# A change to a kernel

A Trainium2 kernel in Tile. Each change is traced through the code before it is run; then its result is given, and at the end why.

## The inputs

From the reference program:

~~~python
D_MODEL = 1024
BATCH = 1
SEQ = 1024
DEPTH = 1
HEAD_DIM = 64
N_GROUPS_MIX = 4
GROUP_WIDTH = D_MODEL // N_GROUPS_MIX
N_SB_HEADS = GROUP_WIDTH // HEAD_DIM
N_SWA_HEADS = GROUP_WIDTH // HEAD_DIM
N_SWA_KV_HEADS = 2
N_FOX_HEADS = GROUP_WIDTH // HEAD_DIM
SSM_CH_PER_GROUP = 16
N_SSM_GROUPS = GROUP_WIDTH // SSM_CH_PER_GROUP
SSM_STATE = 64
WINDOW = 128
Q_BLOCK = 128
REL_BUCKETS = 32
REL_MAX_DIST = 128
D_FF = 4 * D_MODEL
NORM_EPS = 1e-6
DT_MIN = 1e-3
DT_MAX = 1e-1
N_ADA = 6
IN_SIZES = (GROUP_WIDTH, GROUP_WIDTH, GROUP_WIDTH,
            N_SWA_HEADS * HEAD_DIM, N_SWA_KV_HEADS * HEAD_DIM, N_SWA_KV_HEADS * HEAD_DIM,
            GROUP_WIDTH, GROUP_WIDTH, GROUP_WIDTH, N_FOX_HEADS,
            GROUP_WIDTH)
IN_WIDTH = sum(IN_SIZES)
STRICT_LOWER = np.tril(np.ones((Q_BLOCK, Q_BLOCK), dtype=bool), -1)
LOWER_INCL = np.tril(np.ones((Q_BLOCK, Q_BLOCK), dtype=bool), 0)
SUFFIX = np.tril(np.ones((Q_BLOCK, Q_BLOCK), dtype=np.float32), -1)
~~~

The reference program's inputs, by name, type and shape:

~~~text
x: float32 [1, 1024, 1024]
c: float32 [1, 1024]
w_ada: float32 [1, 1024, 6144]
b_ada: float32 [1, 6144]
norm1_gain: float32 [1, 1024]
norm2_gain: float32 [1, 1024]
w_in: float32 [1, 1024, 2308]
rel_bias: float32 [32, 4]
sinks: float32 [1, 4]
forget_bias: float32 [1, 4]
lam_re: float32 [1, 16, 64]
lam_im: float32 [1, 16, 64]
log_dt: float32 [1, 16]
ssm_b_re: float32 [1, 16, 64, 16]
ssm_b_im: float32 [1, 16, 64, 16]
ssm_c_re: float32 [1, 16, 16, 64]
ssm_c_im: float32 [1, 16, 16, 64]
ssm_d: float32 [1, 16, 16]
w_glu: float32 [1, 256, 256]
b_glu: float32 [1, 256]
out_gain: float32 [1, 1024]
w_out: float32 [1, 1024, 1024]
w_mlp_in: float32 [1, 1024, 4096]
w_mlp_out: float32 [1, 4096, 1024]
final_gain: float32 [1024]
~~~

## The kernel

This version passes the check below. Parts that the changes do not touch are left out, as marked.

~~~python
import math
from contextlib import ExitStack, nullcontext
import concourse.bass as bass
import concourse.tile as tile
from concourse import mybir
from concourse.masks import make_identity
from concourse._compat import with_exitstack
F32 = mybir.dt.float32
F32R = mybir.dt.float32r
BF16 = mybir.dt.bfloat16
I32 = mybir.dt.int32
AF = mybir.ActivationFunctionType
ALU = mybir.AluOpType
AX = mybir.AxisListType
PSUM = bass.MemoryType.PSUM
DRAM = bass.MemoryType.DRAM
P = 128
S = 1024
D = 1024
KT = D // P
NT = S // P
HD = 64
DFF = 4096
EPS = 1e-6
NEG = -1e30
SB_Q, SB_K, SB_V, SW_Q, SW_K, SW_V, FX_Q, FX_K, FX_V, FX_F, SSM_U = (
    0, 256, 512, 768, 1024, 1152, 1280, 1536, 1792, 2048, 2052)
@with_exitstack
def tile_trunk(ctx: ExitStack, tc: tile.TileContext, a: dict, out: bass.AP):
    nc = tc.nc
    V, A, G, T, SY = nc.vector, nc.scalar, nc.gpsimd, nc.tensor, nc.sync
    A.preload_act_table_set("natural_log_exp_and_others")
    const = ctx.enter_context(tc.tile_pool(name="const", bufs=1))
    dram = ctx.enter_context(tc.tile_pool(name="dram", bufs=1, space=DRAM))
    QD = [dram.tile([P, 3, S], F32, name=f"qd{i}") for i in range(6)]
    KD = [dram.tile([P, 2, S], F32, name=f"kd{i}") for i in range(5)]
    OD = [dram.tile([256, 256], F32, name=f"od{j}") for j in range(4)]
    UD = dram.tile([256, 8, P], F32, name="ud")
    YD = dram.tile([P, 16, P], F32, name="yd")
    RD = dram.tile([4, 384], F32, name="rd")
    MD = [dram.tile([1, D], F32, name=f"md{j}") for j in range(6)]
    FD = dram.tile([4, S], F32, name="fd")
    XD = [dram.tile([256, D], F32, name=f"xd{j}") for j in range(4)]
    HH = [dram.tile([P, 7, 512], F32, name=f"hh{i}") for i in range(16)]
    ident = const.tile([P, P], F32, name="ident")
    make_identity(nc, ident)
    identb = const.tile([P, P], BF16, name="identb")
    V.tensor_copy(identb, ident)
    ones = const.tile([P, P], F32, name="ones")
    V.memset(ones, 1.0)
    zero = const.tile([P, P], F32, name="zero")
    V.memset(zero, 0.0)
    tri = const.tile([P, P], F32, name="tri")
    G.affine_select(out=tri, in_=ones, pattern=[[1, P]], compare_op=ALU.is_ge,
                    fill=0.0, base=0, channel_multiplier=-1)
    mask_sb = const.tile([P, P], BF16, name="mask_sb")
    mask_fx = const.tile([P, P], BF16, name="mask_fx")
    cols = const.tile([P, 96], F32, name="cols")
    h1s = const.tile([P, KT], F32, name="h1s")
    h1b = const.tile([P, KT], F32, name="h1b")
    h2s = const.tile([P, KT], F32, name="h2s")
    h2b = const.tile([P, KT], F32, name="h2b")
    cact = const.tile([P, KT], F32, name="cact")
    nsink = const.tile([P, 4], F32, name="nsink")
    fbias = const.tile([P, 4], F32, name="fbias")
    fpre = const.tile([P, 4, NT], F32, name="fpre")
    ogc = cols[:, 16:24]
    bgc = cols[:, 32:34]
    w_in = a["w_in"][0]
    def rsqrt_mean(pool, ss, n, width, tag, bufs=2):
        v = pool.tile([P, width], F32, name=f"{tag}v", tag=f"{tag}v", bufs=bufs)
        r = pool.tile([P, width], F32, name=f"{tag}r", tag=f"{tag}r", bufs=bufs)
        t = pool.tile([P, width], F32, name=f"{tag}t", tag=f"{tag}t", bufs=bufs)
        V.tensor_scalar(v, ss, 1.0 / n, EPS, op0=ALU.mult, op1=ALU.add)
        A.activation(r, v, AF.Ln)
        A.activation(r, r, AF.Exp, scale=-0.5)
        V.tensor_tensor(t, r, r, op=ALU.mult)
        V.tensor_tensor(t, t, v, op=ALU.mult)
        V.tensor_scalar(t, t, -0.5, 1.5, op0=ALU.mult, op1=ALU.add)
        V.tensor_tensor(r, r, t, op=ALU.mult)
        return r
    def norm_rows(pool, xt, sq, tag):
        ss = pool.tile([P, 1], F32, tag=f"{tag}ss", name="ss", bufs=2)
        A.activation(sq, xt, AF.Square, accum_out=ss)
        return rsqrt_mean(pool, ss, D, 1, tag)
    WB, WA, XB, XQ = 5, 7, 4, 1
    RW, RC, LA, WS, FIRST, EB = 2, 6, 4, 2, 2, 4
    LB, RH = 2, 8
    EL = 2
    MS = [5, 5, 5, 1]
    RC2 = max(MS) + LB + 1
    MARK = (1, 3)
    SWU, SWN, QB, KB = 12, 2, 6, 4
    NZ, TP, S4, NW, NWT = 2, 2, 8, 4, 2
    keep = tc.alloc_tile_pool(name="keep", bufs=1)
    psm = tc.alloc_tile_pool(name="psm", bufs=1, space=PSUM)
    ps1 = tc.alloc_tile_pool(name="ps1", bufs=1, space=PSUM)
    wst = tc.alloc_tile_pool(name="wst", bufs=1, side="right")
    ev = tc.alloc_tile_pool(name="ev", bufs=1, side="right")
    hT = [[ev.tile([P, KT, 512], F32R, name=f"hT_{nm}") for nm in ("hi", "lo")]]
    ev1 = tc.alloc_tile_pool(name="ev1", bufs=1, side="right")
    xtp = tc.alloc_tile_pool(name="xtp", bufs=1, side="right")
    last = None
    def then(out, in_):
        nonlocal last
        with tc.issue_after(last) if last else nullcontext():
            last = SY.dma_start(out=out, in_=in_).ins
    early = tc.alloc_tile_pool(name="early", bufs=1)
    r8 = lambda x: x.rearrange("(k p) -> k p", p=P)
    crow = early.tile([8, P], F32, name="crow")
    then(out=crow, in_=r8(a["c"][0]))
    xr = a["x"][0].rearrange("(t p) d -> t p d", p=P)
    def load_rows(ts):
        xs = []
        for t in ts:
            xt = early.tile([P, D], F32, tag="x", bufs=XB, name="xt")
            then(out=xt, in_=xr[t])
            xs.append(xt)
        return xs
    x0 = load_rows(range(4))
    rows = early.tile([P, P], F32, name="rows")
    V.memset(rows, 0.0)
    then(out=rows[0:8, :], in_=r8(a["norm1_gain"][0]))
    then(out=rows[34:50, :], in_=r8(a["b_ada"][0, 0:2 * D]))
    then(out=rows[8:16, :], in_=r8(a["norm2_gain"][0]))
    then(out=rows[16:24, :], in_=r8(a["out_gain"][0]))
    then(out=rows[32:34, :], in_=r8(a["b_glu"][0]))
    then(out=rows[64:72, :], in_=a["lam_re"][0].rearrange("(t g) p -> t (g p)", g=2))
    then(out=rows[72:80, :], in_=a["lam_im"][0].rearrange("(t g) p -> t (g p)", g=2))
    tps = ps1.tile([P, 512], F32, tag="tp", bufs=TP, name="tps")
    T.transpose(tps[:, 0:8], crow, ident[0:8, 0:8])
    sg = early.tile([P, KT], F32, name="sg")
    ccol = early.tile([P, KT], F32, name="ccol")
    V.tensor_copy(ccol, tps[:, 0:8])
    A.activation(sg, ccol, AF.Exp, scale=-1.0)
    V.tensor_scalar(sg, sg, 1.0, None, op0=ALU.add)
    V.reciprocal(sg, sg)
    V.tensor_tensor(cact, sg, ccol, op=ALU.mult)
    cact32 = early.tile([P, KT, 32], F32, name="cact32")
    V.tensor_copy(cact32, cact[:, :, None].to_broadcast([P, KT, 32]))
    mtmp = early.tile([P, P], F32, tag="mtmp", name="mtmp")
    G.affine_select(out=mtmp, in_=zero, pattern=[[-1, P]], compare_op=ALU.is_gt,
                    fill=NEG, base=0, channel_multiplier=1)
    V.tensor_copy(mask_sb, mtmp)
    mtmp2 = early.tile([P, P], F32, tag="mtmp", name="mtmp2")
    G.affine_select(out=mtmp2, in_=zero, pattern=[[-1, P]], compare_op=ALU.is_ge,
                    fill=NEG, base=0, channel_multiplier=1)
    V.tensor_copy(mask_fx, mtmp2)
    tps = ps1.tile([P, 512], F32, tag="tp", bufs=TP, name="tps")
    T.transpose(tps[:, 0:96], rows[0:96, :], ident[0:96, 0:96])
    V.tensor_copy(cols, tps[:, 0:96])
    def load_w(src, c0, n, act=False, pool=wst, tag="w", eng=V, ks=range(0, KT, 2), dma=SY.dma_start):
        parts = []
        for k in ks:
            raw = wst.tile([P, 2, 260], F32, tag="raw", bufs=2, name="raw")
            dma(out=raw[:, :, 0:n], in_=src[k * P:k * P + 256, c0:c0 + n].rearrange("(k p) c -> p k c", p=P))
            c, m = (260, WB) if pool is wst else (256, 4)
            h = pool.tile([P, 2, c], F32R, tag=f"{tag}h", bufs=m, name="wh")
            l = pool.tile([P, 2, c], F32R, tag=f"{tag}l", bufs=m, name="wl")
            (A.copy if act else V.tensor_copy)(h[:, :, 0:n], raw[:, :, 0:n])
            eng.tensor_tensor(l[:, :, 0:n], raw[:, :, 0:n], h[:, :, 0:n], op=ALU.subtract)
            parts += [(h[:, x], l[:, x]) for x in range(2)]
        return parts
    def turn(pst, tag, xs, f):
        ps = pst.tile([P, 4, P], F32, tag=tag, bufs=NZ if tag == "z" else 2, name="ps")
        for t in range(4):
            T.transpose(ps[:, t, :], xs[t][:, f * P:(f + 1) * P], ident)
        return ps.rearrange("p t k -> p (t k)")
    def modulate(pool, src, f, sc, bi, dst_hi, dst_lo, eng):
        h32 = pool.tile([P, 512], F32, tag="o", bufs=2, name="h32")
        V.tensor_scalar(h32, src, sc[:, f:f + 1], bi[:, f:f + 1], op0=ALU.mult, op1=ALU.add)
        A.activation(dst_hi, src, AF.Identity, bias=bi[:, f:f + 1], scale=sc[:, f:f + 1])
        eng.tensor_tensor(dst_lo, h32, dst_hi, op=ALU.subtract)
    def norm(xs):
        for x in xs:
            sq = ev.tile([P, D], F32, tag="e", bufs=2, name="sq")
            r = norm_rows(early, x, sq, "n1")
            V.tensor_scalar(x, x, r[:, 0:1], None, op0=ALU.mult)
    def shift_scale(n):
        ps = ps1.tile([P, 512], F32, tag="pv", bufs=1, name="ps")
        for k in range(KT):
            wa = early.tile([P, 2, 256], F32, tag="wa", bufs=WA, name="wa")
# ... lines 183 to 187 left out
        row = early.tile([P, P], F32, tag="row", bufs=2, name="row")
        A.copy(row, ps[:, 0:P])
        ps = ps1.tile([P, P], F32, tag="z", bufs=NZ, name="ps")
# ... lines 191 to 198 left out
    xT = xtp.tile([P, KT, 512], F32, name="xT")
# ... lines 200 to 212 left out
    prep = tc.alloc_tile_pool(name="prep", bufs=1, side="right")
    hT.append([ev1.tile([P, KT, 512], F32R, name=f"hT1_{nm}") for nm in ("hi", "lo")])
    for f in range(KT):
        modulate(early, turn(ps1, "z", x1, f), f, h1s, h1b, hT[1][0][:, f], hT[1][1][:, f], G if f % 2 else V)
    def mm3(ps, w, x, first, last, more=False):
        (wh, wl), (xh, xl) = w, x
        T.matmul(ps, wh, xh, start=first, skip_group_check=more, stop=False)
        T.matmul(ps, wh, xl, start=False, skip_group_check=more, stop=False)
        T.matmul(ps, wl, xh, start=False, skip_group_check=more, stop=last)
    def fm_unit(c0, evac, nb=2, w=None, act=False, halves=(0, 1), bank=None):
        w = w or load_w(w_in, c0, nb * P, act)
        for half in halves:
            for b in range(nb):
                ps = bank(b) if bank else psm.tile([P, 512], F32, tag="mm", bufs=2, name="ps")
                bs = slice(b * P, (b + 1) * P)
                for k in range(KT):
                    mm3(ps, (w[k][0][:, bs], w[k][1][:, bs]), (hT[half][0][:, k], hT[half][1][:, k]),
                        k == 0, k == KT - 1)
                evac(b, half, ps)
    def evac_qk(dst, scale, rows):
        def f(b, half, ps):
            e = ev.tile([P, 2, 512], F32R, tag="e", bufs=2, name="e")
            A.activation(e[:, 0], ps, AF.Copy, scale=scale)
            V.scalar_tensor_tensor(out=e[:, 1], in0=ps, scalar=scale, in1=e[:, 0], op0=ALU.mult, op1=ALU.subtract)
            for r in range(0, rows, 2):
                n = min(2, rows - r)
                SY.dma_start(out=dst[b][:, r:r + n, half * 512:(half + 1) * 512], in_=e[:, 0:n].bitcast(F32))
        return f
    def tm_unit(c0, n, v, extra=None, act=False):
        w = load_w(w_in, c0, n, act)
        for t in range(NT):
            ps = psm.tile([P, 512], F32, tag="mm", bufs=2, name="ps")
            ts = slice(t % 4 * P, t % 4 * P + P)
            for k in range(KT):
                mm3(ps[:, 0:n], (hT[t // 4][0][:, k, ts], hT[t // 4][1][:, k, ts]), (w[k][0][:, 0:n], w[k][1][:, 0:n]),
                    k == 0, k == KT - 1)
            A.copy(v[:, t, :], ps[:, 0:256])
            if extra is not None:
                extra(t, ps)
    SPARE = lambda b: (ps1 if b else psm).tile([P, 512], F32, tag="tp" if b else "ss", bufs=TP if b else 1, name="ps")
    def ada_rest(js, wide, tile, row):
        ps = psm.tile([P, 512], F32, tag="ss", name="ps")
# ... lines 255 to 271 left out
    def rest(x):
        for _ in x:
            pass
    v_sb = keep.tile([P, NT, 256], F32, name="v_sb")
# ... lines 276 to 281 left out
    att = tc.alloc_tile_pool(name="att", bufs=2)
    hd = tc.alloc_tile_pool(name="hd", bufs=2)
    params = tc.issue_after(last)
    params.__enter__()
    ld = prep.tile([8, 2], F32, name="ld")
    SY.dma_start(out=ld, in_=a["log_dt"][0].rearrange("(t g) -> t g", g=2))
    br = prep.tile([P, 8, 16], F32, name="br")
    bi = prep.tile([P, 8, 16], F32, name="bi")
    for t, nm in ((br, "ssm_b_re"), (bi, "ssm_b_im")):
        SY.dma_start(out=t, in_=a[nm][0].rearrange("(t g) p h -> (g p) t h", g=2))
    cl = prep.tile([P, 2, 2, HD], F32, name="cl")
    for r, nm in enumerate(("ssm_c_re", "ssm_c_im")):
        SY.dma_start(out=cl[:, r], in_=a[nm][0].rearrange("(b g) h p -> (g h) b p", b=2))
    dskip = prep.tile([16, 256], F32, name="dskip")
    SY.dma_start(out=dskip, in_=a["ssm_d"].rearrange("o g h -> o (g h)").to_broadcast([16, 256]))
    mag8 = const.tile([P, 8], F32, name="mag8")
    ED = dram.tile([2, P, 8, P], F32, name="ed")
    TD = dram.tile([P, 16, 8, 16], F32, name="td")
    WD = dram.tile([2, P, 8, P], F32, name="wd")
    VTD = dram.tile([2, P, 8, P], F32, name="vtd")
    def ssm_prep(pp):
        n_small = [0]
        def small():
            n_small[0] += 1
            return pp.tile([P, 8], F32, name=f"s{n_small[0]}")
        def ts(x, s1, op0, s2=None, op1=None):
            o = small()
            if op1 is None:
                V.tensor_scalar(o, x, s1, None, op0=op0)
            else:
                V.tensor_scalar(o, x, s1, s2, op0=op0, op1=op1)
            return o
        def tt(x, y, op):
            o = small()
            V.tensor_tensor(o, x, y, op=op)
            return o
        def stt(x, s, y, op0, op1):
            o = small()
            V.scalar_tensor_tensor(out=o, in0=x, scalar=s, in1=y, op0=op0, op1=op1)
            return o
        MUL, ADD, SUB = ALU.mult, ALU.add, ALU.subtract
        MAGIC = 12582912.0
        def horner(x, cs):
            acc = ts(x, cs[-1], MUL)
            for c in cs[-2::-1]:
                acc = stt(acc, c, x, ADD, MUL)
            return acc
        def exp_parts(x):
            xc = ts(x, -87.0, ALU.max, 88.0, ALU.min)
            n = ts(ts(xc, 1.4426950408889634, MUL, MAGIC, ADD), MAGIC, SUB)
            r = stt(n, -0.693359375, xc, MUL, ADD)
            r = stt(n, 2.12194440e-4, r, MUL, ADD)
            p = horner(r, [1.0, 1 / 2, 1 / 6, 1 / 24, 1 / 120, 1 / 720, 1 / 5040, 1 / 40320])
            ni = pp.tile([P, 8], I32, name=f"ni{n_small[0]}")
            V.tensor_copy(ni, ts(n, 127.0, ADD))
            sh = pp.tile([P, 8], I32, name=f"sh{n_small[0]}")
            V.tensor_scalar(sh, ni, 23, None, op0=ALU.logical_shift_left)
            sc = stt(x, -87.0, sh.bitcast(F32), ALU.is_ge, MUL)
            return p, sc
        lr, li = cols[:, 64:72], cols[:, 72:80]
        ldx = pp.tile([8, 2, HD], F32, name="ldx")
        V.tensor_copy(ldx, ld[:, :, None].to_broadcast([8, 2, HD]))
        ps = psm.tile([P, 512], F32, tag="ss", bufs=1, name="ps")
# ... lines 345 to 373 left out
        pr = pp.tile([P, 9, 8], F32, name="pr")
        pi = pp.tile([P, 9, 8], F32, name="pi")
# ... lines 376 to 379 left out
        def cmul(o_re, o_im, x_re, x_im, y_re, y_im, t1, t2, eng=V):
            eng.tensor_tensor(t1, x_re, y_re, op=MUL)
            eng.tensor_tensor(t2, x_im, y_im, op=MUL)
            eng.tensor_tensor(o_re, t1, t2, op=SUB)
            eng.tensor_tensor(t1, x_re, y_im, op=MUL)
            eng.tensor_tensor(t2, x_im, y_re, op=MUL)
            eng.tensor_tensor(o_im, t1, t2, op=ADD)
        c1 = pp.tile([P, 4, 8], F32, name="c1")
        c2 = pp.tile([P, 4, 8], F32, name="c2")
# ... lines 389 to 393 left out
        for _ in range(2):
# ... lines 395 to 397 left out
        def square(ur, ui):
            return tt(tt(ur, ur, MUL), tt(ui, ui, MUL), SUB), stt(ur, 2.0, ui, MUL, MUL)
        for _ in range(3):
# ... lines 401 to 403 left out
        big = lambda nm: pp.tile([P, 8, P], F32, tag=nm[0], bufs=2, name=nm)
# ... lines 405 to 416 left out
        ct = pp.tile([P, 4, 8, 16], F32, name="ct")
        bbr = pp.tile([P, 8, 16], F32, name="bbr")
        bbi = pp.tile([P, 8, 16], F32, name="bbi")
# ... lines 420 to 426 left out
        ps = psm.tile([P, 4, P], F32, tag="ss", bufs=1, name="ps")
# ... lines 428 to 446 left out
        cb = pp.tile([P, 2, 8, 32], F32, tag="o", bufs=2, name="cb")
# ... lines 448 to 452 left out
        kt = pp.tile([P, 256], F32, name="kt")
        ps = psm.tile([P, 256], F32, tag="ss", name="ps")
# ... lines 455 to 462 left out
        z2 = pp.tile([P, 256], F32, name="z2")
# ... lines 464 to 470 left out
        for r, q in enumerate((qr, qi)):
            for b in range(2):
                ps = psm.tile([P, 4, P], F32, tag="ss", name="ps")
                for t in range(4):
                    T.transpose(ps[:, t, :], q[:, 4 * b + t].rearrange("p k h -> p (k h)"), ident)
                vt = pp.tile([P, 4, P], F32, tag="o", bufs=2, name="vt")
# ... lines 477 to 479 left out
    BD = dram.tile([2, P, 2, 256], F32, name="bd")
    def window_bias(pp):
        big = lambda nm: pp.tile([P, 8, P], F32, tag="q", bufs=2, name=nm).rearrange("p a b -> p (a b)")
        rel = pp.tile([33, 4], F32, name="rel")
# ... lines 484 to 487 left out
        ps = psm.tile([P, 512], F32, tag="ss", bufs=1, name="ps")
# ... lines 489 to 492 left out
        flip = pp.tile([P, P], F32, name="flip")
# ... lines 494 to 498 left out
        for h in range(2):
            ps = psm.tile([P, 512], F32, tag="ss", bufs=1, name="ps")
# ... lines 501 to 509 left out
    keep2 = tc.alloc_tile_pool(name="keep2", bufs=1)
    v_fx = keep2.tile([P, NT, 256], F32, name="v_fx")
    v_sw = keep2.tile([P, NT, P], F32, name="v_sw")
    ssm = tc.alloc_tile_pool(name="ssm", bufs=1)
    mark = None
    def load_k(kd):
        kk = [[None, None], [None, None]]
        for n in (1, 0):
            for x in range(2):
                kk[x][n] = hd.tile([P, 512], F32R, tag="kk", bufs=KB, name="kk")
                SY.dma_start(out=kk[x][n].bitcast(F32), in_=kd[x * HD:x * HD + HD, :, n * 512:n * 512 + 512])
        return kk
    def load_q(qd, h, c0, c1):
        s = []
        for r in range(2):
            s.append(att.tile([P, c1 - c0], F32R, tag=f"s{r}", bufs=QB, name=f"s{r}"))
            load = SY.dma_start(out=s[r].bitcast(F32), in_=qd[h * HD:h * HD + HD, r:r + 2, c0:c1])
        return s, load.ins
    def by_pair(row, qd, kd, v, beside):
        nonlocal mark
        for p in range(2):
            kk = load_k(kd[p])
            for j in (3, 2, 1, 0):
                q = [load_q(qd[p], x, j * 256, j * 256 + 256) for x in range(2)]
# ... lines 534 to 537 left out
                for i in (2 * j, 2 * j + 1):
                    beside(8 * p + 6 - 2 * j + i % 2)
                    ws = []
                    for x in range(2):
                        w, r = row(q[x][0], kk[x], i, r, 2 * p + x)
                        ws.append([(w[:, b * P:(b + 1) * P], b) for b in range(i + 1)])
                    pv = mix(ws, v, cols_of, i, pv, r is not None)
                put(v[:, 2 * j:2 * j + 2, p * P:p * P + P], pv, r)
    def score(q, kk, i, n, stop):
        z = ps1.tile([P, 512], F32, tag="z", bufs=NZ, name="z")
        qs = slice((i % 2) * P, (i % 2) * P + P)
        n = max(n, 256)
        for r in range(2):
            T.matmul(z[:, 0:n], q[r][:, qs], kk[:, 0:n], start=r == 0, stop=stop and r == 1)
        return z
    def chunks(K):
        return [(512, K), (0, 512)] if K > 512 else [(0, K)]
    def sb_row(q, kk, i, r, h):
        K = P * (i + 1)
        w = att.tile([P, S], F32, tag="w", bufs=NW, name="w")
        after = None
        for c0, c1 in chunks(K):
            n = c1 - c0
            z = score(q, kk[c0 // 512], i, n, c1 != K)
            if c1 == K:
                T.matmul(z[:, n - P:n], identb, mask_sb, start=False, stop=True)
            aa = att.tile([P, 512], F32, tag="a", bufs=4, name="aa")
            tt = att.tile([P, 512], F32, tag="t", bufs=3, name="tt")
# ... lines 566 to 571 left out
            V.tensor_tensor_scan(aa[:, 0:n][:, ::-1], tt[:, 0:n][:, ::-1], aa[:, 0:n][:, ::-1],
                                 0.0 if after is None else after, op0=ALU.add, op1=ALU.add)
            after = aa[:, 0:1]
            V.tensor_tensor(x, x, aa[:, 0:n], op=ALU.subtract)
        A.activation(w[:, 0:K], w[:, 0:K], AF.Exp)
        return w, None
    def fx_row(q, kk, i, r, h):
        K = P * (i + 1)
        w = att.tile([P, S], F32, tag="w", bufs=NW, name="w")
        m = att.tile([P, 4], F32, tag="m", bufs=4, name="m")
        cs = chunks(K)
        for x, (c0, c1) in enumerate(cs):
            n = c1 - c0
            z = score(q, kk[c0 // 512], i, n, c1 != K)
            if c1 == K:
                T.matmul(z[:, n - P:n], identb, mask_fx, start=False, stop=True)
            V.tensor_tensor_reduce(out=w[:, c0:c1], in0=z[:, 0:n], in1=gates(h, c0 // 512)[:, 0:n], scale=1.0,
                                   scalar=-3e38, op0=ALU.add, op1=ALU.max, accum_out=m[:, x:x + 1])
        if len(cs) == 2:
            V.tensor_scalar(m[:, 2:3], m[:, 0:1], m[:, 1:2], -1.0, op0=ALU.max, op1=ALU.mult)
        else:
            V.tensor_scalar(m[:, 2:3], m[:, 0:1], -1.0, None, op0=ALU.mult)
        A.activation(w[:, 0:K], w[:, 0:K], AF.Exp, bias=m[:, 2:3], accum_out=m[:, 3:4])
        r = r or att.tile([P, 2, 2], F32, tag="r", bufs=3, name="r")
        V.reciprocal(r[:, i % 2, h % 2:h % 2 + 1], m[:, 3:4])
        return w, r
    copies = [0]
    def mix(ws, v, hs, i, pv, both):
        pv = pv or ps1.tile([P, 2, P], F32, tag="pv", bufs=1, name="pv")
        todo = [(x, ws[x][n], n) for n in range(len(ws[0])) for x in range(2)]
        for c in range(0, len(todo), 4):
            part = todo[c:c + 4]
            tp = ps1.tile([P, 4, P], F32, tag="tp", bufs=TP, name="tp")
            for b, (x, (w, kb), n) in enumerate(part):
                T.transpose(tp[:, b, :], w, ident)
            wt = att.tile([P, 4, P], F32, tag="wt", bufs=NWT, name="wt")
            copies[0] += 1
            (A.copy if copies[0] % 2 and both else V.tensor_copy)(wt[:, 0:len(part)], tp[:, 0:len(part)])
            for b, (x, (w, kb), n) in enumerate(part):
                T.matmul(pv[x * HD:x * HD + HD, i % 2, :], v[:, kb, hs[x]], wt[:, b, :],
                         start=n == 0, stop=n == len(ws[0]) - 1)
        return pv
    def put(o, pv, r):
        if r is None:
            V.tensor_copy(o, pv)
            return
        rw = att.tile([P, 2, 2, HD], F32, tag="rw", bufs=2, name="rw")
        V.tensor_copy(rw, r[:, :, :, None].to_broadcast([P, 2, 2, HD]))
        ps = ps1.tile([P, 2, P], F32, tag="tp", bufs=TP, name="ps")
        for t in range(2):
            T.matmul(ps[:, t, :], rw[:, t].rearrange("p x d -> p (x d)"), ident, start=True, stop=True)
        rb = att.tile([P, 2, P], F32, tag="rw", bufs=2, name="rb")
        A.copy(rb, ps)
        V.tensor_tensor(o, pv, rb, op=ALU.mult)
    def sw_rows(q, kk, i, r, B, p):
        K = 256 if i else P
        z = ps1.tile([P, 2, 256], F32, tag="z", bufs=NZ, name="z")
        w = att.tile([P, 2, 256], F32, tag="t", bufs=3, name="w")
        m = att.tile([P, 4, 2], F32, tag="m", bufs=4, name="m")
        hs = slice(2 * p, 2 * p + 2)
        for x in range(2):
            for k in range(2):
                T.matmul(z[:, x, :], q[x][0][k][:, (i % 2) * P:(i % 2) * P + P], kk[:, 0:256],
                         start=k == 0, stop=k == 1)
            V.tensor_tensor_reduce(out=w[:, x, 0:K], in0=z[:, x, 0:K], in1=B[:, x, 256 - K:256], scale=1.0,
                                   scalar=-3e38, op0=ALU.add, op1=ALU.max, accum_out=m[:, 0, x:x + 1])
        V.scalar_tensor_tensor(out=m[:, 1], in0=m[:, 0], scalar=-1.0, in1=nsink[:, hs], op0=ALU.mult, op1=ALU.min)
        V.tensor_tensor(m[:, 2], m[:, 1], nsink[:, hs], op=ALU.subtract)
        for x in range(2):
            A.activation(w[:, x, 0:K], w[:, x, 0:K], AF.Exp, bias=m[:, 1, x:x + 1], accum_out=m[:, 3, x:x + 1])
        A.activation(m[:, 2], m[:, 2], AF.Exp)
        V.tensor_tensor(m[:, 3], m[:, 3], m[:, 2], op=ALU.add)
        V.reciprocal(r[:, i % 2], m[:, 3])
        return w
    def sw_units():
        B = [op.tile([P, 2, 256], F32, tag="B", bufs=2, name="B") for _ in range(2)]
        for b, t in enumerate(B):
            SY.dma_start(out=t, in_=BD[b])
        for j in range(4):
            k0 = max(2 * j - 1, 0) * P
            k1 = min(k0 + 384, S)
            kk = [op.tile([P, 384], F32R, tag="kw", bufs=2, name="kk") for _ in range(2)]
            for h in range(2):
                SY.dma_start(out=kk[h][:, 0:k1 - k0].bitcast(F32), in_=KD[2][h * HD:h * HD + HD, :, k0:k1])
            for p in range(2):
                q = [load_q(QD[2 + p], x, j * 256, j * 256 + 256) for x in range(2)]
                pv, r = None, att.tile([P, 2, 2], F32, tag="r", bufs=3, name="r")
                hs = slice(p * HD, p * HD + HD)
                for i in (2 * j, 2 * j + 1):
                    b0 = max(i - 1, 0)
                    w = sw_rows(q, kk[p][:, b0 * P - k0:], i, r, B[p], p)
                    ws = [[(w[:, x, (b - b0) * P:(b - b0 + 1) * P], b) for b in range(b0, i + 1)] for x in range(2)]
                    pv = mix(ws, v_sw, [hs, hs], i, pv, True)
                put(o_sw[:, 2 * j:2 * j + 2, p * P:p * P + P], pv, r)
                yield
    def sw_v(b, half, ps):
        vf = ev.tile([P, 512], F32, tag="e", bufs=2, name="vf")
        A.copy(vf, ps)
        for t in range(4):
            tp = psm.tile([P, 512], F32, tag="mm", bufs=2, name="tp")
            T.transpose(tp[:, 0:P], vf[:, t * P:(t + 1) * P], ident)
            V.tensor_copy(v_sw[:, half * 4 + t, :], tp[:, 0:P])
    def keep_f(t, ps):
        V.tensor_copy(fpre[:, :, t], ps[:, 256:260])
    fb = {}
    def gates(h, n):
        if (h, n) not in fb:
            fb[h, n] = att.tile([P, 512], F32, tag="a", bufs=4, name="f")
            SY.dma_start(out=fb[h, n], in_=FD[h:h + 1, n * 512:n * 512 + 512].to_broadcast([P, 512]))
        return fb[h, n]
    def fox_gates():
        SY.dma_start(out=fbias, in_=a["forget_bias"].to_broadcast([P, 4]))
        g = ev.tile([P, 4, NT], F32, tag="g", bufs=1, name="g")
        V.tensor_tensor(fpre, fpre, fbias[:, :, None].to_broadcast([P, 4, NT]), op=ALU.add)
        A.activation(g, fpre, AF.Abs)
        A.activation(g, g, AF.Exp, scale=-1.0)
        A.activation(g, g, AF.Ln, bias=1.0)
        V.tensor_scalar(fpre, fpre, -1.0, 0.0, op0=ALU.mult, op1=ALU.max)
        V.tensor_tensor(fpre, fpre, g, op=ALU.add)
        ps = psm.tile([P, 512], F32, tag="mm", bufs=2, name="ps")
        T.matmul(ps[0:32, 0:P], fpre.rearrange("p h t -> p (h t)"), tri, start=True, stop=True)
        cs = ev.tile([32, P], F32, tag="cs", bufs=1, name="cs")
        V.tensor_copy(cs, ps[0:32, 0:P])
        bl = ev.tile([32, 32], F32, tag="bl", bufs=1, name="bl")
        SY.dma_start(out=bl, in_=a["before"])
        ps = psm.tile([P, 512], F32, tag="mm", bufs=2, name="ps")
        T.matmul(ps[0:32, 0:1], bl, cs[:, P - 1:P], start=True, stop=True)
        cr = ev.tile([32, 1], F32, tag="cr", bufs=1, name="cr")
        V.tensor_copy(cr, ps[0:32, 0:1])
        V.tensor_scalar(cs, cs, cr[:, 0:1], None, op0=ALU.add)
        SY.dma_start(out=FD.rearrange("h (t k) -> (h t) k", k=P), in_=cs)
    def ssm_u(b, half, ps):
        u = ev.tile([P, 8, 64], F32, tag="e", bufs=2, name="u")
        A.copy(u[:, ::-1, :], ps.rearrange("p (c s) -> p s c", s=8))
        SY.dma_start(out=UD[b * P:(b + 1) * P, :, half * 64:(half + 1) * 64], in_=u)
    def ssm_main(sp):
        MUL, ADD, SUB = ALU.mult, ALU.add, ALU.subtract
        C0 = 2.0 * math.sqrt(2.0 / math.pi)
        def mid():
            return sp.tile([P, 4, P], F32, tag="s4", bufs=S4, name="mid")
        def sigmoid(x):
            e = mid()
            A.activation(e, x, AF.Abs)
            A.activation(e, e, AF.Exp, scale=-1.0)
            A.activation(e, e, AF.Ln, bias=1.0)
            V.scalar_tensor_tensor(out=x, in0=x, scalar=0.0, in1=e, op0=ALU.min, op1=ALU.subtract)
            A.activation(x, x, AF.Exp)
        fl = lambda y: y.rearrange("p t c -> p (t c)")
        for half in range(2):
            ts, gs = slice(4 * half, 4 * half + 4), slice(8 * half, 8 * half + 8)
            U = sp.tile([P, 8, P], F32, tag="U", bufs=2, name="U")
# ... lines 723 to 734 left out
            for r, (x, y) in enumerate(((t1, t4), (t3, t2))):
                v = psm.tile([P, 4, P], F32, tag="ss", name="v")
# ... lines 737 to 756 left out
            tm = sp.tile([P, 8, P], F32, tag="U", bufs=2, name="tm")
            SY.dma_start(out=tm, in_=TD[:, gs].rearrange("q g i h -> q g (i h)"))
            wm = [mid(), mid()]
            for r in range(2):
                SY.dma_start(out=wm[r], in_=WD[r][:, ts, :])
            for par in range(2):
                ps = psm.tile([P, 4, P], F32, tag="ss", name="ps")
                q = slice(par * HD, par * HD + HD)
                for n in range(4):
                    T.matmul(ps[:, n, :], tm[:, 2 * n + par, :], U[:, 2 * n + par, :], start=True, stop=False)
                    for r in range(2):
                        T.matmul(ps[:, n, :], wm[r][q, n, :], xs[r][q, n, :], start=False, stop=r == 1)
                y2 = mid()
                A.activation(y2, ps, AF.Square)
                V.tensor_scalar(y2, y2, C0 * 0.044715, C0, op0=MUL, op1=ADD)
                V.tensor_tensor(y2, y2, ps, op=MUL)
                sigmoid(y2)
                V.tensor_tensor(y2, y2, ps, op=MUL)
                SY.dma_start(out=YD[:, gs.start + par:gs.stop:2, :], in_=y2)
        wg = sp.tile([P, 2, 256], F32, tag="wg", name="wg")
        SY.dma_start(out=wg, in_=a["w_glu"][0].rearrange("(k p) c -> p k c", p=P))
        yt = [sp.tile([P, 8, P], F32, tag="U", bufs=2, name="yt") for _ in range(2)]
        for g in range(16):
            SY.dma_start(out=yt[g // 8][16 * (g % 8):16 * (g % 8) + 16],
                        in_=YD[:, g, :].rearrange("(i h) c -> h i c", h=16))
        for b in range(2):
            for half in range(2):
                cs = slice(64 * half, 64 * half + 64)
                ps = psm.tile([P, 512], F32, tag="ss", name="ps")
                pv = ps.rearrange("p (i c) -> p i c", c=64)
                for k in range(2):
                    T.matmul(pv, wg[:, k, b * P:(b + 1) * P], yt[k][:, :, cs], start=k == 0, stop=k == 1)
                sgm = sp.tile([P, 8, 64], F32, tag="s4", bufs=S4, name="sgm")
                A.activation(sgm, pv, AF.Identity, bias=bgc[:, b:b + 1])
                sigmoid(sgm.rearrange("p i c -> p (i c)").rearrange("p (t k) -> p t k", k=P))
                o = sp.tile([P, 64, 8], F32, tag="s4", bufs=S4, name="o")
                V.tensor_tensor(o.rearrange("p c i -> p i c"), sgm, yt[b][:, :, cs], op=MUL)
                for j in range(2):
                    SY.dma_start(out=OD[2 * half + j][b * P:(b + 1) * P, :],
                                 in_=o[:, 32 * j:32 * j + 32, :].rearrange("p c i -> p (c i)"))
    def beside(x, n):
        def f(u):
            for _ in range(n):
                next(x, None)
        return f
    def ada_all():
        for js in ((2, 4), (3, 5)):
            yield from ada_rest(js, D, lambda: ssm.tile([P, D], F32, tag="U", bufs=2, name="wa"),
                                ssm.tile([P, 512], F32, tag="s4", bufs=S4, name="row"))
    ada = ada_all()
    by_pair(sb_row, QD[0:2], KD[0:2], v_sb, beside(ada, 3))
    rest(ada)
    for j, t in ((4, h2s), (3, h2b)):
        SY.dma_start(out=t, in_=MD[j].rearrange("o (k p) -> p (o k)", p=P))
    V.tensor_scalar(h2s, h2s, 1.0, None, op0=ALU.add)
    V.tensor_tensor(h2s, h2s, cols[:, 8:16], op=ALU.mult)
    fm_unit(FX_Q, evac_qk(QD[4:6], 1.0 / 8.0, 3))
    fm_unit(FX_K, evac_qk(KD[3:5], 1.0, 2))
    tm_unit(FX_V, 260, v_fx, extra=keep_f)
    fox_gates()
    fm_unit(SSM_U, ssm_u)
    ssm_main(ssm)
    xp = xpa = op = o_sw = sw = None
    def beside_fx(u):
        nonlocal xp, xpa, op, o_sw, sw
        if u < SWU or u % 2:
            return
        if sw is None:
            fm_unit(SW_Q, evac_qk(QD[2:4], 1.0 / 8.0, 3))
            fm_unit(SW_K, evac_qk(KD[2:3], 1.0, 2), nb=1)
            fm_unit(SW_V, sw_v, nb=1)
            ev1.release()
            ev.release()
            wst.release()
            xp = tc.alloc_tile_pool(name="xp", bufs=1, side="right")
            xpa = tc.alloc_tile_pool(name="xpa", bufs=1, side="right")
            op = tc.alloc_tile_pool(name="op", bufs=1, side="right")
            o_sw = op.tile([P, NT, 256], F32, name="o_sw")
            sw = sw_units()
            return
        for _ in range(SWN):
            next(sw, None)
    by_pair(fx_row, QD[4:6], KD[3:5], v_fx, beside_fx)
    rest(sw)
    g1bc = op.tile([P, D], F32, name="g1bc")
    SY.dma_start(out=g1bc, in_=MD[2].to_broadcast([P, D]))
    def out_weights(g):
        h = op.tile([P, 2, D], F32R, tag="wo", bufs=4, name="woh")
        l = op.tile([P, 2, D], F32R, tag="wo", bufs=4, name="wol")
        for b in range(2):
            raw = op.tile([P, D], F32, tag="raw", bufs=1, name="raw")
            SY.dma_start(out=raw, in_=a["w_out"][0, g * 256 + b * P:g * 256 + b * P + P, :])
            V.tensor_tensor(raw, raw, g1bc, op=ALU.mult)
            A.copy(h[:, b], raw)
            V.tensor_tensor(l[:, b], raw, h[:, b], op=ALU.subtract)
        return h, l
    turns = [0]
    def mm_bank():
        return psm.tile([P, 512], F32, tag="mm", bufs=2, name="ps")
    def mm_or_z():
        turns[0] += 1
        return mm_bank() if turns[0] % 2 else ps1.tile([P, 512], F32, tag="z", bufs=NZ, name="ps")
    def mm_or_t():
        turns[0] += 1
        return mm_bank() if turns[0] % 2 else ps2.tile([P, 512], F32, tag="h", bufs=3, name="ps")
    rows_of = {0: v_sb, 1: o_sw, 2: v_fx}
    def mixed(g, j):
        mh = op.tile([P, 2, 2, P], F32R, tag="mh", bufs=2, name="mh")
        ml = op.tile([P, 2, 2, P], F32R, tag="ml", bufs=2, name="ml")
        if g == 3:
            o = op.tile([P, 2, 2, P], F32, tag="o", bufs=2, name="o")
            SY.dma_start(out=o, in_=OD[j].rearrange("(b p) (t q) -> p b t q", p=P, q=P))
        else:
            o = rows_of[g][:, 2 * j:2 * j + 2].rearrange("p t (b q) -> p b t q", b=2)
        sq = op.tile([P, 2, 2, P], F32, tag="o", bufs=2, name="sq")
        A.activation(sq, o, AF.Square)
        ps = psm.tile([P, 512], F32, tag="ss", name="ps")
        for t in range(2):
            for b in range(2):
                T.matmul(ps[:, t:t + 1], sq[:, b, t], ones[:, 0:1], start=b == 0, stop=b == 1)
        r = rsqrt_mean(op, ps[:, 0:2], 256, 2, "gn")
        for b in range(2):
            og = ogc[:, 2 * g + b:2 * g + b + 1]
            A.activation(mh[:, b], o[:, b], AF.Copy, scale=og)
            V.scalar_tensor_tensor(out=ml[:, b], in0=o[:, b], scalar=og, in1=mh[:, b],
                                   op0=ALU.mult, op1=ALU.subtract)
        return mh, ml, r
    def project(j, w, m, bank):
        (wh, wl), (mh, ml, r) = w, m
        for t in range(2):
            for n in range(2):
                ns = slice(n * 512, (n + 1) * 512)
                ps = bank()
                for b in range(2):
                    mm3(ps, (mh[:, b, t], ml[:, b, t]), (wh[:, b, ns], wl[:, b, ns]), b == 0, b == 1)
                x = x1[2 * j + t][:, ns]
                V.scalar_tensor_tensor(out=x, in0=ps, scalar=r[:, t:t + 1], in1=x, op0=ALU.mult, op1=ALU.add)
    def ahead(items, first, then):
        m = first(items[0])
        for n, x in enumerate(items):
            m, now = first(items[n + 1]) if n + 1 < len(items) else None, m
            then(x, now)
    def start(gj):
        g, j = gj
        w = out_weights(g) if j == 0 else None
        if g == 0:
            with tc.issue_after(mark):
                SY.dma_start(out=xts[j], in_=a["x"][0, j * 256:(j + 1) * 256, :].rearrange("(t p) d -> p t d", p=P))
        return w, mixed(g, j)
    def add(gj, m):
        nonlocal w
        w = m[0] or w
        project(gj[1], w, m[1], mm_bank if gj[0] == 0 else mm_or_z)
    w = None
    xts = [(xpa if n < 2 else xp).tile([P, 2, D], F32, name=f"x1_{n}") for n in range(4)]
    x1 = [x[:, t] for x in xts for t in range(2)]
    ahead([(g, j) for g in (0, 2) for j in range(4)], start, add)
    ssm.release()
    keep2.release()
    hd.release()
    att.release()
    keep.release()
    ps1.release()
    ps2 = tc.alloc_tile_pool(name="ps2", bufs=1, space=PSUM)
    rg = tc.alloc_tile_pool(name="rg", bufs=1, reuse_waits="tile")
    ma = tc.alloc_tile_pool(name="ma", bufs=1, reuse_waits="tile")
    hp = tc.alloc_tile_pool(name="hp", bufs=1, reuse_waits="tile")
    def parts4(pool, name):
        return [[pool.tile([P, 512], F32R, name=f"{name}{nm}{k}") for nm in "hl"] for k in range(4)]
    b11, b21, b22 = [parts4(hp, f"b{n}") for n in (11, 21, 22)]
    w1, w2 = a["w_mlp_in"][0], a["w_mlp_out"][0]
    NP = DFF // 256
    used = {"x": 0, "y": 2}
    def bank(kind):
        n = used[kind] % 4
        used[kind] += 1
        pool, tag, bufs = ((ps2, "h", 3) if n < 3 else (psm, "ss", 1)) if kind == "x" else (
            (ps2, "t", 2) if n < 2 else (psm, "mm", 2))
        return pool.tile([P, 512], F32, tag=tag, bufs=bufs, name=kind)
    def split(pool, tag, src, bufs):
        hi = pool.tile([P, 512], F32R, tag=f"{tag}h", bufs=bufs, name="hi")
        lo = pool.tile([P, 512], F32R, tag=f"{tag}l", bufs=bufs, name="lo")
        shape = (lambda t: t.rearrange("p (k c) -> p k c", k=4)) if len(src.shape) == 3 else (lambda t: t)
        A.copy(shape(hi), src)
        V.tensor_tensor(shape(lo), src, shape(hi), op=ALU.subtract)
        return hi, lo
    raws, made, where = {}, {}, {}
    def load_w1(i):
        raws[i] = ma.tile([P, 2048], F32, tag="raw", bufs=RW, name="raw")
        G.dma_start(out=raws[i].rearrange("p (k c) -> p k c", k=KT),
                    in_=w1[:, i * 256:i * 256 + 256].rearrange("(k p) c -> p k c", p=P))
    def w1_part(i, n):
        if n == 0 and i + RW - 1 < NP:
            load_w1(i + RW - 1)
        r = raws[i].rearrange("p (k x c) -> p k x c", k=KT, x=2)
        a11, a12, a21, a22 = [r[:, 4 * k:4 * k + 4, x] for x in range(2) for k in range(2)]
        if n in (2, 5):
            made[i, n] = ma.tile([P, 4, P], F32, tag=f"s{n}", bufs=WS if n == 2 else 1, name="s")
# ... lines 955 to 967 left out
    def next_parts():
        while steps and len(queue) <= LA:
            queue.append(w1_part(*steps.pop(0)))
        return queue.pop(0)
    def product(ps, wp, b, first):
        for k in range(4):
            ks = slice(k * P, k * P + P)
            mm3(ps, (wp[0][:, ks], wp[1][:, ks]), b[k], first and k == 0, k == 3, not first)
    def norm2(j, y):
        SY.dma_start(out=XD[j].rearrange("(t p) d -> p t d", p=P), in_=xts[j])
        for t in range(2):
            sq = op.tile([P, D], F32, tag="raw", bufs=1, name="sq")
            r = norm_rows(op, xts[j][:, t], sq, "n2")
            V.tensor_scalar(y[:, t], xts[j][:, t], r[:, 0:1], None, op0=ALU.mult)
        return [y[:, 0], y[:, 1]]
    for i in range(RW - 1):
        load_w1(i)
    def half0(fs):
        for f in fs:
            hi, lo = (b11, b21)[f // 4][f % 4]
            modulate(op, turn(ps2, "t", xn, f), f, h2s, h2b, hi, lo, V)
# ... lines 989 to 1001 left out
    hq = tc.alloc_tile_pool(name="hq", bufs=1, side="right", reuse_waits="tile")
    tt = tc.alloc_tile_pool(name="tt", bufs=1, reuse_waits="tile")
    t1, t2, t3, t4 = [parts4(hq, f"t{n}") for n in range(1, 5)]
    def copy_of(ps):
        t = ma.tile([P, 512], F32, tag="e", bufs=EB, name="e")
        A.copy(t, ps)
        return t
    banks = []
    for _ in range(FIRST):
# ... lines 1011 to 1016 left out
    def modulated(ps, f, dst):
        A.activation(dst, ps, AF.Identity, bias=h2b[:, f:f + 1], scale=h2s[:, f:f + 1])
        return dst
    def parts_of(src, part):
        A.copy(part[0], src)
        V.tensor_tensor(part[1], src, part[0], op=ALU.subtract)
    us, bs = [[tt.tile([P, 512], F32, name=f"{nm}{k}") for k in range(4)] for nm in "ub"]
    for k, (u, b) in enumerate(zip(us, bs)):
        ps = turn(psm, "mm", xn, k)
        V.scalar_tensor_tensor(out=u, in0=ps, scalar=h2s[:, k:k + 1], in1=b11[k][0], op0=ALU.mult, op1=ALU.subtract)
        V.scalar_tensor_tensor(out=u, in0=u, scalar=h2b[:, k:k + 1], in1=b11[k][1], op0=ALU.add, op1=ALU.subtract)
# ... lines 1028 to 1033 left out
    for k, (u, b) in enumerate(zip(us, bs)):
        f = tt.tile([P, 512], F32, tag="f", bufs=2, name="f")
        modulated(turn(psm, "mm", xn, 4 + k), 4 + k, f)
        V.tensor_tensor(u, f, u, op=ALU.subtract)
        parts_of(u, t2[k])
# ... lines 1039 to 1048 left out
    mo = tc.alloc_tile_pool(name="mo", bufs=1, reuse_waits="tile")
    free = [x[:, n * 512:n * 512 + 512] for x in x1[4:8] for n in range(2)]
    hs = {}
    def keep_h(i, slot, h):
        SY.dma_start(out=HH[i][:, slot], in_=h)
    def hidden(i, b, x, y=None):
        h = hs[b] = mo.tile([P, 512], F32, tag="h", bufs=5, name="h")
        r = mo.tile([P, 512], F32, tag="r", bufs=2, name="r")
        if y is not None:
            V.tensor_tensor(r, x, y, op=ALU.add)
        else:
# ... lines 1060 to 1084 left out
    def load_hidden(dst=None):
        if stream:
            i, n = stream.pop(0)
            t = hid[i, n] = sr.tile([P, 512], F32, tag="hid", bufs=RH, name="hid") if dst is None else dst
            SY.dma_start(out=t, in_=HH[i][:, n])
    def load_raw(c, kinds):
        load = None
        for kind in kinds:
            for i in c:
                x, n = kind // 2, kind % 2
                raw2[i, kind] = (sr if n else sr1).tile([P, 512], F32, tag=f"raw{kind}", bufs=max(MS), name="raw2")
                load = G.dma_start(out=raw2[i, kind],
                                   in_=w2[(2 * i + x) * P:(2 * i + x + 1) * P, n * 512:n * 512 + 512])
        return load
# ... lines 1099 to 1126 left out
    rg = tc.alloc_tile_pool(name="rg2", bufs=1, reuse_waits="tile")
    sr1 = tc.alloc_tile_pool(name="sr1", bufs=1, reuse_waits="tile")
    sc = tc.alloc_tile_pool(name="sc", bufs=1, reuse_waits="tile")
    sr = tc.alloc_tile_pool(name="sr", bufs=1, reuse_waits="tile")
    sx = tc.alloc_tile_pool(name="sx", bufs=1, side="right", reuse_waits="tile")
    acc = [sx.tile([P, D], F32, name=f"acc{t}") for t in range(NT)]
    g2bc = sx.tile([P, D], F32, name="g2bc")
    fg = sx.tile([P, D], F32, name="fg")
    def both_parts(c, n, i):
        c11, c12, c21, c22 = [raw2[i, kind] for kind in range(4)]
        if n in (2, 5):
            made[i, n] = sr.tile([P, 512], F32, tag=f"s{n}", bufs=max(MS) if n == 2 else 2, name="s")
# ... lines 1139 to 1153 left out
    def next_both():
        while steps and len(queue) <= LB:
            c, n, i = steps.pop(0)
            queue.append(both_parts(c, n, i))
            at = chunks.index(c)
            if i == c[-1] and at + 1 < len(chunks):
                load_raw(chunks[at + 1], {3: (0,), 5: (2, 1), 6: (3,)}.get(n, ()))
        return queue.pop(0)
    def gate(i, kind):
        V.tensor_tensor(raw2[i, kind], raw2[i, kind], g2bc[:, kind % 2 * 512:kind % 2 * 512 + 512], op=ALU.mult)
    def last_parts():
        h, w = [], []
        for kind in range(4):
            gate(NP - 1, kind)
            h.append(split(rg, "a", hid[NP - 1, kind], RC2))
            w.append(split(sc, "c", raw2[NP - 1, kind], RC2))
        return h, w
    def take(c, t, n, ps):
        x = acc[t][:, n * 512:n * 512 + 512]
        if (t, n) in where:
            V.tensor_tensor(x, x, ps, op=ALU.add)
        else:
            where[t, n] = True
            A.copy(x, ps)
    rest_of = {}
    def gated(t, n):
        if t not in rest_of:
            rest_of[t] = x1[4 + t % 4]
            SY.dma_start(out=rest_of[t], in_=XD[t // 2][t % 2 * P:t % 2 * P + P, :])
        cs = slice(n * 512, n * 512 + 512)
        V.tensor_tensor(acc[t][:, cs], acc[t][:, cs], g2bc[:, cs], op=ALU.mult)
        V.tensor_tensor(acc[t][:, cs], acc[t][:, cs], rest_of[t][:, cs], op=ALU.add)
    def finish(ts):
        n = len(ts)
        ss = sx.tile([P, 2, 2], F32, tag="n3ss", bufs=2, name="ss")
        for x, t in enumerate(ts):
            for h in range(2):
                sq = sx.tile([P, 512], F32, tag="sq", bufs=2, name="sq")
                A.activation(sq, acc[t][:, h * 512:h * 512 + 512], AF.Square, accum_out=ss[:, h, x:x + 1])
        V.tensor_tensor(ss[:, 0, 0:n], ss[:, 0, 0:n], ss[:, 1, 0:n], op=ALU.add)
        r = rsqrt_mean(sx, ss[:, 0, 0:n], D, n, f"n3{n}")
        for x, t in enumerate(ts):
            for h in range(2):
# ... lines 1197 to 1201 left out
    for _ in range(RH):
        load_hidden()
    def product2(ps, parts, t, first):
        for b, (h, c) in enumerate(parts):
            ts = slice(t * P, t * P + P)
            mm3(ps, (h[0][:, ts], h[1][:, ts]), c, first and b == 0, b == len(parts) - 1, not first)
    reads = [(0, 0), (0, 0), (4, 1), (0, 1), (0, 1), (4, 1), (4, 0)]
    on_x = (0, 3, 5, 6)
    done = {1: (0, 0), 4: (0, 1), 5: (4, 1), 6: (4, 0)}
    for c in chunks[:-1]:
        if c is chunks[-2]:
            with tc.issue_after(last):
                SY.dma_start(out=g2bc, in_=MD[5].to_broadcast([P, D]))
                SY.dma_start(out=fg, in_=a["final_gain"].rearrange("(o d) -> o d", o=1).to_broadcast([P, D]))
        xs, ys = [None] * 4, [None] * 4
        for n in range(7):
            parts = [next_both() for _ in c]
            for t in range(4):
# ... lines 1220 to 1225 left out
                take(c, t + reads[n][0], reads[n][1], ps)
                if c is chunks[-2] and n in done:
                    gated(t + done[n][0], done[n][1])
    ha, wa = last_parts()
    for t in range(NT):
        for n in range(2):
# ... lines 1232 to 1236 left out
            take(c, t, n, ps)
        if t % 2 or t == 6:
            finish({1: (0, 1), 3: (2, 3), 5: (4, 5)}.get(t, (t,)))
    sr.release()
# ... lines 1241 to 1245 left out
    ps2.release()
    psm.release()
def shape_constants():
    import numpy as np
# ... lines 1250 to 1259 left out
    before = (i[:, None] // 8 == i[None] // 8) & (i[:, None] < i[None])
    return {"onehot": onehot, "before": before.astype(np.float32)}
_INS = ['x', 'c', 'w_ada', 'b_ada', 'norm1_gain', 'norm2_gain', 'w_in', 'rel_bias', 'sinks',
# ... lines 1263 to 1265 left out
_OUTS = [((1, 1024, 1024), 'float32')]
def kernel(**inputs):
# ... lines 1268 to 1276 left out
    for name, v in given.items():
        arrays[f"in_{name}_dram"] = v
        aps[name] = nc.dram_tensor(f"in_{name}_dram", v.shape, _mybir.dt.from_np(v.dtype), kind="ExternalInput").ap()
    outs = []
    for i, (shape, dtype) in enumerate(_OUTS):
        dt = _mybir.dt.from_np(_np.dtype(dtype))
        outs.append(nc.dram_tensor(f"out_{i}_dram", shape, dt, kind="ExternalOutput").ap())
# ... lines 1284 to 1288 left out
~~~

## The check

Each version is built for the chip and then run in the instruction-level simulator with its race detector on. The run must end, and the outputs must be finite and agree with the reference within bounds. A version can fail by a data race, a semaphore race, a deadlock, NaN or inf, wrong values, a read of memory that it has not written, or a refusal by the build. The simulator fills memory that was never written with NaN and refuses most reads of bytes that still belong to an earlier tile. Tile gives a tile its slot at its first write; tiles of one tag take their slots in the order in which the code first writes them, while other ready work may be reordered; a deadlock over slots is found when the kernel is built.

## Change 1, to the kernel above

~~~diff
--- before.py
+++ after.py
@@ -90,7 +90,7 @@
     MS = [5, 5, 5, 1]
     RC2 = max(MS) + LB + 1
     MARK = (1, 3)
-    SWU, SWN, QB, KB = 12, 2, 6, 4
+    SWU, SWN, QB, KB = 6, 1, 6, 4
     NZ, TP, S4, NW, NWT = 2, 2, 8, 4, 2
     keep = tc.alloc_tile_pool(name="keep", bufs=1)
     psm = tc.alloc_tile_pool(name="psm", bufs=1, space=PSUM)
@@ -650,7 +650,7 @@
         for j in range(4):
             k0 = max(2 * j - 1, 0) * P
             k1 = min(k0 + 384, S)
-            kk = [op.tile([P, 384], F32R, tag="kw", bufs=2, name="kk") for _ in range(2)]
+            kk = [op.tile([P, 384], F32R, tag="kw", bufs=3, name="kk") for _ in range(2)]
             for h in range(2):
                 SY.dma_start(out=kk[h][:, 0:k1 - k0].bitcast(F32), in_=KD[2][h * HD:h * HD + HD, :, k0:k1])
             for p in range(2):
@@ -819,7 +819,7 @@
     xp = xpa = op = o_sw = sw = None
     def beside_fx(u):
         nonlocal xp, xpa, op, o_sw, sw
-        if u < SWU or u % 2:
+        if u < SWU or (sw is None and u % 2):
             return
         if sw is None:
             fm_unit(SW_Q, evac_qk(QD[2:4], 1.0 / 8.0, 3))
@@ -870,7 +870,7 @@
             o = rows_of[g][:, 2 * j:2 * j + 2].rearrange("p t (b q) -> p b t q", b=2)
         sq = op.tile([P, 2, 2, P], F32, tag="o", bufs=2, name="sq")
         A.activation(sq, o, AF.Square)
-        ps = psm.tile([P, 512], F32, tag="ss", name="ps")
+        ps = mm_bank() if g in (0, 2) else psm.tile([P, 512], F32, tag="ss", name="ps")
         for t in range(2):
             for b in range(2):
                 T.matmul(ps[:, t:t + 1], sq[:, b, t], ones[:, 0:1], start=b == 0, stop=b == 1)
~~~

### Trace

1. Diff in order.
   - Constants: `SWU` 12 to 6, `SWN` 2 to 1.
   - `sw_units`: tag `kw` goes from 2 to 3 slots of 384 fp32, 1536 more bytes per partition in pool `op`.
   - `beside_fx`: the parity test now holds only while `sw is None`. Together with the constants, this moves the SW projections, the pool releases and the `sw_units` trips to other values of u.
   - `mixed`: for g 0 and 2 the [P, 512] PSUM tile comes from tag `mm` (2 banks) instead of `ss` (1 bank).

2. Values of u. `beside(8 * p + 6 - 2 * j + i % 2)` gives 0 and 1 for p=0, j=3, then 6 and 7 for p=0, j=0, then 8 to 15 for p=1. Before: projections at u=12, two trips at u=14, the remainder in `rest(sw)`. Now: projections at u=6, then one trip at each of u=7 to 15. That is nine calls against eight yields. The ninth runs off the generator's end and `next(sw, None)` absorbs it.

3. Do the earlier releases at u=6 strand a user of `ev`, `ev1` or `wst`? FX_Q, FX_K, FX_V, `fox_gates`, `SSM_U` and the SW units are all traced before the releases. `fx_row` uses no tile of `ev`, `ev1` or `wst`. `v_sw`, QD[2:4] and KD[2] are written at u=6, before the first trip at u=7. This closes.

4. `kw` with three slots: j=0 takes two. At j=1 the first tile takes the third slot and the second waits for `kk[0]` of j=0, whose readers are all earlier code. No cycle. The total of `op` with the left-hand pools cannot be formed, since several `ssm` lines are left out; growth is 1.5 KiB.

5. `mm_bank()` in `mixed`: `ps[:, 0:2]` is written by four small matmuls and read once, by the `tensor_scalar` in `rsqrt_mean`. Nothing later is needed to free it, and `project` takes its banks afterwards. VectorE may read PSUM. The t columns accumulate one after another, each opened by `start=b == 0`, so neither pending sum is cut off. This closes.

6. What is live at an odd u? In `by_pair`, one `pv` serves both rows: `pv = mix(ws, v, cols_of, i, pv, r is not None)`, and `put(...)` reads it after the loop over i. `beside` runs before each row. At u=7 (p=0, j=0, i=1), row i=0 has already written `pv[..., 0, :]`. Row i=1 and `put` are still to be traced. Lines 534 to 537 are left out, but the printed call passes row 0's tile into row 1 either way.

7. The trip at u=7 starts with `pv, r = None, ...`, and its `mix` makes another `ps1.tile([P, 2, P], F32, tag="pv", bufs=1, name="pv")`. The only slot belongs to the fx `pv` until its `put` has read it. Can the scheduler avoid this by letting fx row i=1 and its `put` go ahead of the blocked sw matmul?

8. Follow tag `wt`, `NWT` = 2. The sw trip covers i=0 and i=1. Row 0 has one block for each of two heads, so one `wt` tile, A. Row 1 has two blocks for each head, four parts, one `wt` tile, B. Both are filled by copies from `tp`, which need no `pv`. Their readers are `T.matmul(pv[...], ..., wt[:, b, :])` on the sw `pv`, which has no slot. A and B both stay held.

9. Fx row i=1 has two blocks for each of two heads, hence one `tp` and one `wt` tile, C. C is first written after A and B within its tag, and both slots are occupied. Its copy waits for A to be freed. A waits for the sw `pv`; that waits for the fx `pv` to be released; that needs the row i=1 matmuls and `put`; and those need C. The cycle closes through two tags, so reordering other ready work cannot break it.

10. Did the even-only schedule have the cycle? At u=14 the trips run before row i=0 of a j, after the previous `put`, so the old `pv` can drain. The dropped `u % 2` test was what kept the trips between pairs. Other shared tags leave room: `s0`/`s1` hold at most four of six at the pair, and `r` at most two of three.

11. Ranking: the `pv`/`wt` cycle holds on every schedule and is met when slots are assigned. A shortage of space from 1.5 KiB remains only possible. The forecast is a deadlock over slots found by the build, first at u=7.

Verdict before the run: it deadlocks (chance of passing: 3 in 100).

### Result

The version deadlocked.

~~~text
DeadlockException: Deadlock detected!
Tile pv_4918 (needed by I-4924, InstMatmult from kernel.py::611) is waiting for a slot of tag 'pv' (without tag= or offset=, a tile's tag is its name) of pool 'ps1' (bufs=1); all of that tag's slots are held by pv_4877.
Tile wt_4986 (needed by I-4987, InstTensorCopy from kernel.py::609) is waiting for a slot of tag 'wt' (without tag= or offset=, a tile's tag is its name) of pool 'att' (bufs=2); all of that tag's slots are held by wt_4922, wt_4947.
Tile tp_5065 (needed by I-5066, InstMatmult from kernel.py::606) is waiting for a slot of tag 'tp' (without tag= or offset=, a tile's tag is its name) of pool 'ps1' (bufs=2); all of that tag's slots are held by tp_4981, tp_5042.
Tile rw_5076 (needed by I-5077, InstTensorCopy from kernel.py::619) is waiting for a slot of tag 'rw' (without tag= or offset=, a tile's tag is its name) of pool 'att' (bufs=2); all of that tag's slots are held by rb_4958, rb_4997.
Tile kk_5722 (needed by I-5724, InstDMACopy from kernel.py::655) is waiting for a slot of tag 'kw' of pool 'op' (bufs=3); all of that tag's slots are held by kk_5163, kk_5457, kk_5458.
Tile z_5400 (needed by I-5401, InstMatmult from kernel.py::551) is waiting for a slot of tag 'z' (without tag= or offset=, a tile's tag is its name) of pool 'ps1' (bufs=2); all of that tag's slots are held by z_5335, z_5363.
Tile w_5336 (needed by I-5340, InstCustomDveAnt from kernel.py::636) is waiting for a slot of tag 't' of pool 'att' (bufs=3); all of that tag's slots are held by w_5050, w_5176, w_5204.
Tile s0_5606 (needed by I-5607, InstDMACopy from kernel.py::526) is waiting for a slot of tag 's0' (without tag= or offset=, a tile's tag is its name) of pool 'att' (bufs=6); all of that tag's slots are held by s0_5318, s0_5322, s0_5330, s0_5461, s0_5465, s0_5602.
[cut]
~~~

## Trying a fix

Steps 7 to 9 found this. `pv_4918` is the sw tile waiting on the fx `pv_4877`; `wt_4922` and `wt_4947` are A and B, and `wt_4986` is C. PSUM's eight banks are all allotted, so the repair must keep trips between pairs: restore the parity test.

~~~diff
--- before.py
+++ after.py
@@ -820,5 +820,5 @@
     def beside_fx(u):
         nonlocal xp, xpa, op, o_sw, sw
-        if u < SWU or (sw is None and u % 2):
+        if u < SWU or u % 2:
             return
         if sw is None:
~~~

Trips now run at u=8, 10, 12 and 14, each after the preceding `put` and before row i=2j, so no half-filled fx `pv` blocks the sw one. `rest(sw)` takes the other four yields. The early projections, `SWN` of 1, third `kw` slot and `mm_bank()` stay. The remaining risk is the 1.5 KiB in `op`, whose total cannot be formed; the `mm` tile in `mixed` is read before `project` needs banks. A pass is much the likelier outcome. Chance of passing: 88 in 100.

The patched version passed the check.

The run confirms that trips kept between pairs build and pass, with three `kw` slots and `mm_bank()` in place; it was not run on a chip. The patch cures the fault and gives up the trips at odd u, leaving four yields to `rest(sw)`. "the repair must keep trips between pairs" is too strong: a third `wt` slot would also break the cycle of step 9 (not run).

## Why change 1 failed

The rule comes from the stated Tile behaviour: a slot is given at first write, and tiles of one tag are first written in code order. Work that waits for a slot of a full tag must therefore not hold every slot of another tag in which the full tag's holder still needs one. Before the change, the parity test protected these lines: trips fell before row i=0, when the previous `put` no longer depended on later code.

On a chip. The build stops while the instructions are being ordered, so no program exists and nothing reaches a chip.

The trace in hindsight. The forecast before the first run was right, and by the true cause. Steps 6 to 9 decided it, and they hold.

Step 6 noted the left-out lines 534 to 537, but the printed `pv = mix(...)` call and the later `put` suffice. Step 4 left the space for 1536 more bytes open; the patched version keeps `kw` at three slots and passes, so the space is there. Step 5's `mm_bank()` use also stands in the patched version.

To carry over. When a change moves interleaved work to a new point in a loop, check whether the tiles live across that point fill every slot of a tag that both sides use, as the fx tile fills the one slot of `pv` here. Then count whether the blocked side's tiles fill a second shared tag in which the holder still needs a slot.
